# A change to a kernel

A Trainium2 kernel in raw Bass. Each change is traced through the code before it is run; then its result is given, and at the end why.

## The inputs

From the reference program:

~~~python
D_MODEL = 1024
BATCH = 1
SEQ = 2048
DEPTH = 1
DEC_BATCH = 1
DEC_SEQ = 256
PAST_LEN = 128
D_MIX = D_MODEL
D_HYENA = D_MIX // 2
HYENA_GROUPS = 8
HYENA_ORDER = 2
SHORT_CONV = 3
FILTER_BANDS = 16
FILTER_EMB = 1 + 2 * FILTER_BANDS
FILTER_HIDDEN = 64
N_DIR = 2
DECAY_MIN = -math.log(1e-2) / 1.5
DECAY_MAX = -math.log(1e-2) / 0.3
DECAY_SHIFT = 0.05
N_HEADS = 8
QK_NOPE = 64
QK_ROPE = 32
QK_HEAD = QK_NOPE + QK_ROPE
V_HEAD = 64
D_ATTN = N_HEADS * V_HEAD
Q_LORA = 256
KV_LORA = 128
ROPE_THETA = 10000.0
Q_BLOCK = 128
N_EXPERTS = 16
EC_CAPACITY = 2
D_EXPERT = 512
EPS = 1e-6
COL_HYENA = (HYENA_ORDER + 1) * D_HYENA
COL_Q = COL_HYENA + Q_LORA
COL_KV = COL_Q + KV_LORA
D_IN = COL_KV + QK_ROPE
kernel_name = "hymba_hyena_mla_ec_encoder"
~~~

The reference program's inputs, by name, type and shape:

~~~text
x_prompt: float32 [1, 2048, 1024]
x_sample: float32 [1, 256, 1024]
attn_norm: float32 [1, 1024]
w_in: float32 [1, 1024, 1952]
conv_w: float32 [1, 3, 1536]
conv_b: float32 [1, 1536]
filt_w1: float32 [1, 33, 64]
filt_b1: float32 [1, 64]
filt_w2: float32 [1, 64, 64]
filt_b2: float32 [1, 64]
filt_w3: float32 [1, 64, 2048]
filt_freq: float32 [1, 64]
filt_decay: float32 [1, 2, 2, 512]
hyena_bias: float32 [1, 2, 512]
q_a_norm: float32 [1, 256]
w_uq: float32 [1, 256, 768]
kv_a_norm: float32 [1, 128]
w_ukv: float32 [1, 128, 1024]
q_norm: float32 [1, 96]
k_norm: float32 [1, 96]
out_norm: float32 [1, 1024]
w_out: float32 [1, 1024, 1024]
mlp_norm: float32 [1, 1024]
w_router: float32 [1, 1024, 16]
w_gate: float32 [1, 16, 1024, 512]
w_up: float32 [1, 16, 1024, 512]
w_down: float32 [1, 16, 512, 1024]
~~~

## The kernel

This version passes the check below. Parts that the changes do not touch are left out, as marked.

~~~python
import math
from contextlib import ExitStack
# ... lines 3 to 9 stand in the diff
P = 128
D = 1024
KD = D // P
GROUPS = (2048, 256)
T = sum(GROUPS)
NT = T // P
NTP = GROUPS[0] // P
DH = 512
CH = 3 * DH
QL, KVL, RD = 256, 128, 32
CM = QL + KVL + RD
NH, ND, QH, VH = 8, 64, 96, 64
E_N, FE = 16, 512
FEAT, FH = 33, 64
N2 = 64
EPS = 1e-6
U_OFF = (1, GROUPS[0] + 3)
U_ROWS = T + 4
CAPS = tuple(2 * n // E_N for n in GROUPS)
def dft_tables(L):
    N = 2 * L
    N1, T1 = N // N2, L // N2
    J = P // T1
    q = np.arange(N1)
    k1 = np.where(q == 1, N1 // 2, q // 2)
    imag = (q > 1) & (q % 2 == 1)
    t1 = np.arange(T1)
    ang = 2 * np.pi * np.outer(t1, k1) / N1
    fwd = np.where(imag, -np.sin(ang), np.cos(ang))
    inv = fwd.T * np.where(q > 1, 2.0, 1.0)[:, None] / N
    first = np.zeros((2, J, T1, J // 2, N1))
    last = np.zeros((2, J // 2, N1, J, T1))
    for h in range(2):
        for jj in range(J // 2):
            first[h, h * (J // 2) + jj, :, jj, :] = fwd
# ... lines 45 to 71 left out
    return (first.reshape(2, P, P).transpose(1, 0, 2), last.reshape(2, P, P).transpose(1, 0, 2), spec)
def token_order(L):
    T1 = L // N2
    J = P // T1
    i, j, t1 = np.meshgrid(np.arange(N2 // J), np.arange(J), np.arange(T1), indexing="ij")
    return (64 * t1 + i * J + j).reshape(-1)
def feature_tables(L):
    f = np.float32
# ... lines 80 to 86 left out
def tables():
    out = {}
    pos = np.concatenate([np.arange(L, dtype=np.float32) for L in GROUPS])
    inv = np.float32(10000.0) ** (-np.arange(0, RD, 2, dtype=np.float32) / np.float32(RD))
    ang = (pos[:, None] * inv).astype(np.float32)
    out["rope"] = np.concatenate([np.cos(ang), np.cos(ang), -np.sin(ang), np.sin(ang)], 1)
    out["eye"] = np.eye(P)
    for g, L in enumerate(GROUPS):
        out[f"first{g}"], out[f"last{g}"], out[f"spec{g}"] = dft_tables(L)
        out[f"feats{g}"], out[f"negt{g}"], mask = feature_tables(L)
        out[f"mask{g}"] = np.broadcast_to(mask, (FH, L))
    return {"tab_" + k: np.ascontiguousarray(v, dtype=np.float32) for k, v in out.items()}
def in_pairs(eng, n, step):
    step(0, 0)
    step(1, 1)
    if n > 2:
        with eng.Fori(1, n // 2) as i:
# ... lines 104 to 111 left out
    def sem(name):
        TAKEN.append(nc.alloc_semaphore(prefix + name))
        return TAKEN[-1]
# ... lines 115 to 119 left out
def project(nc, io):
    with ExitStack() as ctx:
        def sb(name, shape, dt=F32):
            return ctx.enter_context(nc.sbuf_tensor(name, shape, dt))
        sem = semaphores(nc, ctx, "")
# ... lines 125 to 127 left out
        zero = sb("pj_zero", [4, CH])
# ... lines 129 to 157 left out
        def _(sp):
# ... lines 159 to 162 left out
            def load(t, b, src, again=False):
                if again:
                    sp.wait_ge(normed, t - 1)
                sp.dma_start(x[:, b, :], src).then_inc(x_in[b], 16)
            def store(t, b, row):
                sp.wait_ge(u_moved, 4 * t + 4)
                sp.dma_start(io["U"][bass.ds(row, P), :], u[:, b, 0:CH]).then_inc(u_out[b], 16)
                sp.dma_start(io["C"][rows(t), :], u[:, b, CH:]).then_inc(u_out[b], 16)
# ... lines 171 to 183 left out
        def _(pool):
            pool.memset(zero[:, :], 0.0).then_inc(zeroed, 1)
# ... lines 186 to 189 left out
            for n, r in enumerate(edges):
                pool.dma_start(io["U"][r:r + 1, :], zero[n:n + 1, :]).then_inc(pads, 16)
            def root(t, b):
# ... lines 193 to 195 left out
                pool.tensor_tensor(mse[:, b:b + 1], ms[:, b:b + 1], eps[:, 0:1], ALU.add).then_inc(with_eps, 1)
# ... lines 197 to 253 left out
        def _(dve):
            def norm(t, b):
# ... lines 256 to 258 left out
                dve.tensor_scalar(xn[:, b, :], x[:, b, :], rstd[:, b:b + 1], None, ALU.mult).then_inc(normed, 1)
# ... lines 260 to 267 left out
            for k in range(KD):
                dve.tensor_scalar(w[:, k, :], w[:, k, :], gain[:, k:k + 1], None, ALU.mult).then_inc(scaled, 1)
# ... lines 270 to 279 left out
def latent(nc, io):
    H2 = 2 * NH
    with ExitStack() as ctx:
        def sb(name, shape, dt=F32):
            return ctx.enter_context(nc.sbuf_tensor(name, shape, dt))
        sem = semaphores(nc, ctx, "lt_")
# ... lines 286 to 326 left out
        def _(sp):
# ... lines 328 to 330 left out
            sp.dma_start(gain[:, 0, :], io["q_norm"].to_broadcast([P, QH])).then_inc(wts, 16)
            sp.dma_start(gain[:, 1, :], io["k_norm"].to_broadcast([P, QH])).then_inc(wts, 16)
# ... lines 333 to 353 left out
        def _(pool):
# ... lines 355 to 357 left out
            def front(t, b):
# ... lines 359 to 361 left out
                pool.tensor_tensor(mse[:, b, :], ms[:, b, :], eps[:, 0:2], ALU.add).then_inc(with_eps, 1)
                pool.wait_ge(with_eps, t + 1)
                pool.tensor_tensor(rc[:, b, :], mse[:, b, :], mhalf[:, 0:2], ALU.pow).then_inc(have_rc, 1)
            def back(t, b):
                pool.wait_ge(summed, t + 1)
                pool.tensor_tensor(sse[:, :], ss[:, :], eps[:, :], ALU.add).then_inc(with_eps2, 1)
# ... lines 368 to 373 left out
        def _(act):
            def front(t, b):
# ... lines 376 to 380 left out
                act.activation(junk[:, :], c[:, b, 0:QL], ACT.Square, scale=QL ** -0.5,
                               accum_out=ms[:, b, 0:1]).then_inc(squared, 1)
                act.wait_ge(squared, 2 * t + 1)
                act.activation(junk[:, 0:KVL], c[:, b, QL:QL + KVL], ACT.Square, scale=KVL ** -0.5,
# ... lines 385 to 394 left out
                act.activation(qk[:, b, 0:NH, :], pQ[:, 0:NH * QH].rearrange("p (h d) -> p h d", h=NH),
                               ACT.Copy).then_inc(q_moved, 1)
                act.wait_ge(made, 2 * t + 2)
                act.activation(qk[:, b, NH:, 0:ND], pK[:, :, 0:ND], ACT.Copy).then_inc(k_moved, 1)
# ... lines 399 to 404 left out
                act.activation(sq[:, :, :], qk[:, b, :, :], ACT.Square, scale=QH ** -0.5).then_inc(heads_sq, 1)
            def back(t, b):
# ... lines 407 to 413 left out
                for n in range(4):
                    act.wait_ge(heads_turned, 4 * t + n + 1)
                    act.activation(hT[:, b, 4 * n:4 * n + 4, :], pH[n % 2][0:QH, :, :], ACT.Copy).then_inc(hT_ready, 1)
                act.wait_ge(hT_ready, 4 * t + 4)
                act.dma_start(io["QK"][:, :, rows(t)].rearrange("h d t -> d h t"), hT[:, b, :, :]).then_inc(out_done[b], 16)
                act.dma_start(io["V"][rows(t), :, :], v[:, b, :, :]).then_inc(out_done[b], 16)
# ... lines 420 to 423 left out
        def _(pe):
            pe.wait_ge(wts, WTS)
            pe.wait_ge(scaled, 3)
            def front(t, b):
# ... lines 428 to 436 left out
                for n0, n1 in ((0, 512), (512, NH * QH)):
# ... lines 438 to 446 left out
            def back(t, b):
                pe.wait_ge(roped, t + 1)
                for n in range(4):
                    if not (isinstance(t, int) and t == 0 and n < 2):
                        pe.wait_ge(hT_ready, 4 * t + n - 1)
                    for m in range(4):
                        last = pe.transpose(pH[n % 2][0:QH, m, :], qk[:, b, 4 * n + m, :], eye[:, :])
# ... lines 454 to 456 left out
        def _(dve):
            dve.wait_ge(wts, WTS)
            for k in range(2):
                dve.tensor_scalar(wq[:, k, :], wq[:, k, :], qan[:, k:k + 1], None, ALU.mult).then_inc(scaled, 1)
            dve.tensor_scalar(wkv[:, :], wkv[:, :], kvan[:, 0:1], None, ALU.mult).then_inc(scaled, 1)
            def front(t, b):
                dve.wait_ge(have_rc, t + 1)
                if not early(t):
                    dve.wait_ge(turned, t - 1)
                dve.tensor_scalar(cn[:, b, 0:QL], c[:, b, 0:QL], rc[:, b, 0:1], None, ALU.mult).then_inc(c_normed, 1)
                dve.tensor_scalar(cn[:, b, QL:], c[:, b, QL:QL + KVL], rc[:, b, 1:2], None, ALU.mult).then_inc(c_normed, 1)
                if not early(t):
                    dve.wait_ge(heads_turned, 4 * t - 4)
                dve.tensor_copy(qk[:, b, NH:, ND:], c[:, b, QL + KVL:].unsqueeze(1).to_broadcast([P, NH, RD])
                                ).then_inc(rope_moved, 1)
            def back(t, b):
                x = qk[:, b, :, :]
                turn = x[:, :, ND:]
                half = RD // 2
                dve.wait_ge(heads_sq, t + 1)
                if not (isinstance(t, int) and t == 0):
                    dve.wait_ge(with_eps2, t)
                dve.tensor_reduce(ss[:, :], sq[:, :, :], AX.X, ALU.add).then_inc(summed, 1)
                dve.wait_ge(have_rh, t + 1)
                dve.tensor_tensor(x, x, rh[:, :].unsqueeze(2).to_broadcast([P, H2, QH]), ALU.mult).then_inc(chain, 1)
                dve.wait_ge(chain, 6 * t + 1)
                for g in range(2):
                    dve.tensor_tensor(x[:, NH * g:NH * g + NH, :], x[:, NH * g:NH * g + NH, :],
                                      gain[:, g, :].unsqueeze(1).to_broadcast([P, NH, QH]), ALU.mult).then_inc(chain, 1)
                dve.wait_ge(chain, 6 * t + 3)
                cos, nsin, sin = (rope[:, b, n0:n1].unsqueeze(1).to_broadcast([P, H2, n1 - n0])
                                  for n0, n1 in ((0, RD), (RD, RD + half), (RD + half, 2 * RD)))
                dve.tensor_tensor(ra[:, :, :], turn, cos, ALU.mult).then_inc(chain, 1)
                dve.tensor_tensor(rb[:, :, 0:half], turn[:, :, half:], nsin, ALU.mult).then_inc(chain, 1)
                dve.tensor_tensor(rb[:, :, half:], turn[:, :, 0:half], sin, ALU.mult).then_inc(chain, 1)
# ... lines 492 to 497 stand in the diff
def attend_group(nc, io, g):
    L = GROUPS[g]
    g0 = sum(GROUPS[:g])
# ... lines 501 to 514 stand in the diff
        def ps(name, shape):
# ... lines 516 to 542 stand in the diff
                head(0, 0, True)
                head(1, 1, True)
            with eng.Fori(int(peel), NH // 2 - 1) as i:
                head(2 * i, 0, True)
# ... lines 547 to 615 stand in the diff
            def scores(h, b, n):
# ... lines 617 to 669 stand in the diff
                    dve.wait_ge(max_turned, h)
                dve.tensor_reduce(mx[:, :], mxs[:, :, :], AX.X, ALU.max).then_inc(max_ready, 1)
# ... lines 672 to 705 stand in the diff
def hyena(nc, io):
    for g in range(2):
        hyena_group(nc, io, g)
        clear_semaphores(nc)
def hyena_group(nc, io, g):
    L = GROUPS[g]
    T1 = L // N2
    J = P // T1
    NI = N2 // J
    N1 = 2 * T1
    with ExitStack() as ctx:
        def sb(name, shape, dt=F32):
            return ctx.enter_context(nc.sbuf_tensor(f"hy{g}_{name}", shape, dt))
        s = {"g": g, "PARTS": J if J < 16 else 1, "L": L, "T1": T1, "J": J, "NI": NI, "N1": N1,
             "h2T": sb("h2T", [FH, L]), "h2M": sb("h2M", [FH, L]),
             "acc": sb("acc", [P, 2, DH]), "rn": sb("rn", [P, DH]),
             "z": sb("z", [P, 3 * NI, DH]),
             "first": sb("first", [P, 2, P]), "last": sb("last", [P, 2, P]), "ones": sb("ones", [P, P])}
        filter_features(nc, io, s)
        short_convolution(nc, io, s)
        for order in range(2):
            filter_first_stage(nc, io, s, order)
            signal_first_stage(nc, io, s, order)
            spectrum_products(nc, io, s, order)
            last_stage(nc, io, s, order)
def stage_rows(x, N1):
    return x[0:N2 * N1, :].rearrange("(t b r) c -> b t r c", b=N1 // 2, r=2)
def token_rows(x, s):
    return x.rearrange("(t i j) c -> i j t c", i=s["NI"], j=s["J"])
def copy_parts(eng, s, tile, dram, sem, store=False):
    a, b = dram.shape[0], dram.shape[1]
    n = 1 if a >= 16 else a
    for m in range(n):
        part, whole = (tile, dram) if n == 1 else (tile[m * b:(m + 1) * b, :], dram[m])
        eng.dma_start(*((whole, part) if store else (part, whole))).then_inc(sem, 16)
def filter_features(nc, io, s):
    g, L = s["g"], s["L"]
    C = min(512, L)
    with ExitStack() as ctx:
        def sb(name, shape):
            return ctx.enter_context(nc.sbuf_tensor(f"ff{g}_{name}", shape, F32))
        sem = semaphores(nc, ctx, f"ff{g}_")
# ... lines 748 to 758 left out
        def _(sp):
            for dst, src in ((feats, io[f"tab_feats{g}"]), (mask, io[f"tab_mask{g}"]), (w1, io["filt_w1"][0]),
                             (w2, io["filt_w2"][0]), (b1, io["filt_b1"]), (b2, io["filt_b2"]), (fr, io["filt_freq"]),
                             (s["first"], io[f"tab_first{g}"]), (s["last"], io[f"tab_last{g}"])):
# ... lines 763 to 774 left out
        def _(dve):
            dve.memset(s["ones"][:, :], 1.0)
            for n, (_, _, b, out) in enumerate(layers):
# ... lines 778 to 780 left out
                dve.tensor_scalar(arg[:, :], pA[:, :], b[:, 0:1], fr[:, 0:1], ALU.add, ALU.mult).then_inc(chain, 1)
                dve.wait_ge(chain, STEPS * n + 1)
                dve.tensor_scalar(turns[:, :], arg[:, :], 1 / (2 * math.pi), ROUND, ALU.mult, ALU.add).then_inc(chain, 1)
                dve.wait_ge(chain, STEPS * n + 2)
                dve.tensor_scalar(turns[:, :], turns[:, :], ROUND, None, ALU.subtract).then_inc(chain, 1)
                for m, part in enumerate(TWO_PI):
                    dve.wait_ge(chain, STEPS * n + 3 + m)
                    dve.scalar_tensor_tensor(arg[:, :], turns[:, :], -part, arg[:, :], ALU.mult, ALU.add).then_inc(chain, 1)
# ... lines 789 to 791 left out
            dve.tensor_tensor(s["h2M"][:, :], s["h2T"][:, :], mask[:, :], ALU.mult).then_inc(masked, 1)
# ... lines 793 to 798 left out
def short_convolution(nc, io, s):
    g, L, NI, J = s["g"], s["L"], s["NI"], s["J"]
    with ExitStack() as ctx:
        def sb(name, shape):
            return ctx.enter_context(nc.sbuf_tensor(f"sc{g}_{name}", shape, F32))
        sem = semaphores(nc, ctx, f"sc{g}_")
# ... lines 805 to 813 left out
        def _(sp):
            for m in range(3):
                sp.dma_start(taps[:, m, :], io["conv_w"][0, m:m + 1, :].to_broadcast([P, CH])).then_inc(wts, 16)
            sp.dma_start(taps[:, 3, :], io["conv_b"].to_broadcast([P, CH])).then_inc(wts, 16)
        def load(eng, i, b):
            for m in range(3):
                copy_parts(eng, s, u[:, b, m, :], shifted[m][i], u_in[b])
        def in_tiles(eng, step):
            if NI > 2:
                with eng.Fori(0, NI // 2 - 1) as i:
# ... lines 824 to 837 left out
        def _(pool):
            pool.wait_ge(wts, 64)
            def step(i, b, more):
                pool.wait_ge(u_in[b], PARTS * (24 * i - 24 * b + 48))
                pool.tensor_tensor(u[:, b, 0, :], u[:, b, 0, :], taps[:, 0, :], ALU.mult).then_inc(scaled_pool, 1)
            in_tiles(pool, step)
        @block.vector
        def _(dve):
            dve.wait_ge(wts, 64)
            def step(i, b, more):
                dve.wait_ge(u_in[b], PARTS * (24 * i - 24 * b + 48))
                for m in (1, 2):
                    dve.tensor_tensor(u[:, b, m, :], u[:, b, m, :], taps[:, m, :], ALU.mult).then_inc(scaled, 1)
                dve.wait_ge(scaled, 2 * i + 2)
                dve.tensor_tensor(u[:, b, 1, :], u[:, b, 1, :], taps[:, 3, :], ALU.add).then_inc(summed, 1)
                dve.wait_ge(summed, 4 * i + 1)
                dve.tensor_tensor(u[:, b, 1, :], u[:, b, 1, :], u[:, b, 2, :], ALU.add).then_inc(summed, 1)
                dve.wait_ge(summed, 4 * i + 2)
                dve.wait_ge(scaled_pool, i + 1)
                dve.tensor_tensor(u[:, b, 1, :], u[:, b, 1, :], u[:, b, 0, :], ALU.add).then_inc(summed, 1)
# ... lines 858 to 862 left out
def filter_first_stage(nc, io, s, order):
    g, L, NI, N1 = s["g"], s["L"], s["NI"], s["N1"]
    with ExitStack() as ctx:
        def sb(name, shape):
            return ctx.enter_context(nc.sbuf_tensor(f"fs{g}{order}_{name}", shape, F32))
        sem = semaphores(nc, ctx, f"fs{g}{order}_")
# ... lines 869 to 898 left out
        def pairs(eng, step, lag=None):
# ... lines 900 to 914 left out
        def _(sp):
            for d in range(2):
                at = (2 * d + order) * DH
                sp.dma_start(w3[:, d, :], io["filt_w3"][0, :, at:at + DH]).then_inc(wts, 16)
                sp.dma_start(decay[:, d, :], io["filt_decay"][0, d, order:order + 1, :].to_broadcast([P, DH])).then_inc(wts, 16)
            sp.dma_start(negt[:, :], io[f"tab_negt{g}"]).then_inc(wts, 16)
        @block.gpsimd
        def _(pool):
            def step(i, b):
# ... lines 924 to 926 left out
                pool.tensor_tensor(sd[:, b, 0, :], tap[:, b, 0, :], tap[:, b, 1, :], ALU.add).then_inc(mixed, 1)
                pool.tensor_tensor(sd[:, b, 1, :], tap[:, b, 0, :], tap[:, b, 1, :], ALU.subtract).then_inc(mixed, 1)
            pairs(pool, step)
        @block.scalar
        def _(act):
            act.wait_ge(wts, 80)
            def step(i, b):
# ... lines 934 to 938 left out
                for d in range(2):
                    act.activation(win[:, b, d, :], decay[:, d, :], ACT.Exp, scale=negt[:, bass.ds(i, 1)]).then_inc(windows, 1)
# ... lines 941 to 980 left out
        def _(dve):
# ... lines 982 to 992 left out
            def lag(i, b):
                dve.wait_ge(sized, i + 1)
                dve.wait_ge(summed, i)
                dve.tensor_tensor(s["acc"][:, :, :], s["acc"][:, :, :], size[:, b, :, :], ALU.add).then_inc(summed, 1)
            pairs(dve, step, lag)
            dve.wait_ge(total, 1)
            dve.reciprocal(s["rn"][:, :], pA[0][:, :]).then_inc(total, 1)
# ... lines 1000 to 1003 left out
        sem = semaphores(nc, ctx, f"sf{g}{order}_")
# ... lines 1005 to 1032 left out
def spectrum_products(nc, io, s, order):
    g, N1 = s["g"], s["N1"]
    NB = N1 // 2
    with ExitStack() as ctx:
        def sb(name, shape):
            return ctx.enter_context(nc.sbuf_tensor(f"sp{g}{order}_{name}", shape, F32))
        def ps(name):
            return ctx.enter_context(nc.psum_tensor(f"sp{g}{order}_{name}", [P, DH], F32))
        sem = semaphores(nc, ctx, f"sp{g}{order}_")
# ... lines 1042 to 1055 left out
        def load(eng, n, r):
            k1 = {0: NB, 1: 0}.get(n, n - 1) if isinstance(n, int) else n - 1
            pair = 0 if isinstance(n, int) and n < 2 else n - 1
            eng.dma_start(tab[r][:, :, :], io[f"tab_spec{g}"][k1]).then_inc(step_in[r], 16)
            eng.dma_start(rows_in[r][:, :, :], src[pair]).then_inc(step_in[r], 16)
# ... lines 1061 to 1125 left out
        def _(dve):
            def step(n, r, b):
                for m in range(2):
# ... lines 1129 to 1132 left out
                    dve.tensor_tensor(pk[:, b, m, :], kk[:, b, m, :], pX[b][:, :], ALU.mult).then_inc(multiplied, 1)
            over_steps(dve, step, lambda n, r, b: None)
def last_stage(nc, io, s, order):
    g, L, NI, J = s["g"], s["L"], s["NI"], s["J"]
    g0 = sum(GROUPS[:g])
    with ExitStack() as ctx:
        def sb(name, shape):
            return ctx.enter_context(nc.sbuf_tensor(f"ls{g}{order}_{name}", shape, F32))
        sem = semaphores(nc, ctx, f"ls{g}{order}_")
# ... lines 1142 to 1155 left out
        def load(eng, i, b):
            eng.dma_start(gin[:, b, :, :], io["G"][rows(i, 2 * P), :].rearrange("(h p) c -> p h c", h=2)
                          ).then_inc(g_in[b], 16)
# ... lines 1159 to 1166 left out
        def _(sp):
            sp.dma_start(bias[:, :], io["hyena_bias"][0, order:order + 1, :].to_broadcast([P, DH])).then_inc(wts, 16)
# ... lines 1169 to 1194 left out
        def _(pool):
            pool.wait_ge(wts, 16)
            def step(i, b):
                if not early(i):
                    pool.wait_ge(chain, 3 * i - 4)
                pool.tensor_tensor(zb[:, b, :], tile_of(0, i), bias[:, :], ALU.mult).then_inc(biased, 1)
            in_pairs(pool, NI, step)
        @block.vector
        def _(dve):
            def step(i, b):
                dve.wait_ge(y_made, i + 1)
                dve.tensor_tensor(ynorm[:, b, :], s["rn"][:, :], pY[b][:, :], ALU.mult).then_inc(chain, 1)
                dve.wait_ge(chain, 3 * i + 1)
                dve.wait_ge(biased, i + 1)
                dve.tensor_tensor(ynorm[:, b, :], ynorm[:, b, :], zb[:, b, :], ALU.add).then_inc(chain, 1)
# ... lines 1210 to 1212 left out
                dve.tensor_tensor(out[:, b, :] if order == 1 else tile_of(0, i), ynorm[:, b, :], tile_of(1 + order, i),
                                  ALU.mult).then_inc(chain, 1)
            in_pairs(dve, NI, step)
def merge(nc, io):
    with ExitStack() as ctx:
        def sb(name, shape, dt=F32):
            return ctx.enter_context(nc.sbuf_tensor("mg_" + name, shape, dt))
        def ps(name, shape):
            return ctx.enter_context(nc.psum_tensor("mg_" + name, shape, F32))
        sem = semaphores(nc, ctx, "mg_")
# ... lines 1223 to 1235 left out
        x2 = sb("x2", [P, 2, D])
# ... lines 1237 to 1263 left out
        def load(eng, t, b):
            eng.dma_start(y[:, b, 0:DH], io["YH"][rows(t), :]).then_inc(t_in[b], 16)
            eng.dma_start(y[:, b, DH:], io["YA"][rows(t), :]).then_inc(t_in[b], 16)
            eng.dma_start(x[:, b, :], x_rows(t, ("x_prompt", "x_sample"))).then_inc(t_in[b], 16)
        @block.sync
        def _(sp):
            sp.dma_start(eye[:, :], io["tab_eye"]).then_inc(wts, 16)
            sp.dma_start(ogain[:, :], io["out_norm"]).then_inc(wts, 16)
            sp.dma_start(mgain[:, :], io["mlp_norm"].to_broadcast([P, D])).then_inc(wts, 16)
# ... lines 1273 to 1276 left out
        def _(pool):
# ... lines 1278 to 1280 left out
            def of_y(t, b):
# ... lines 1282 to 1284 left out
                pool.tensor_tensor(mye[:, b, :], my[:, b, :], eps[:, :], ALU.add).then_inc(eps_y, 1)
                pool.wait_ge(eps_y, t + 1)
                pool.tensor_tensor(ry[:, b, :], mye[:, b, :], mhalf[:, :], ALU.pow).then_inc(root_y, 1)
            def step(t, b):
# ... lines 1289 to 1293 left out
                pool.tensor_tensor(mxe[:, b:b + 1], mx[:, b:b + 1], eps[:, 0:1], ALU.add).then_inc(eps_x, 1)
# ... lines 1295 to 1299 left out
        def _(act):
            load(act, 0, 0)
            load(act, 1, 1)
            def square_y(t, b):
# ... lines 1304 to 1307 left out
                for h in range(2):
                    act.activation(junk_y[:, h * DH:(h + 1) * DH], y[:, b, h * DH:(h + 1) * DH], ACT.Square,
                                   scale=DH ** -0.5, accum_out=my[:, b, h:h + 1]).then_inc(squared, 1)
# ... lines 1311 to 1329 left out
            def step(t, b):
# ... lines 1331 to 1344 left out
                act.dma_start(x_rows(t, ("y_prompt", "y_sample")), x2[:, b, :]).then_inc(x2_out[b], 16)
# ... lines 1346 to 1400 left out
        def _(dve):
            def norm_y(t, b):
# ... lines 1403 to 1405 left out
                for h in range(2):
                    dve.tensor_scalar(yn[:, b, h * DH:(h + 1) * DH], y[:, b, h * DH:(h + 1) * DH], ry[:, b, h:h + 1],
                                      None, ALU.mult).then_inc(y_normed, 1)
            def step(t, b):
# ... lines 1410 to 1413 left out
                for h in range(2):
                    dve.tensor_tensor(x2[:, b, h * 512:(h + 1) * 512], x[:, b, h * 512:(h + 1) * 512],
                                      pU[:, h * 512:(h + 1) * 512], ALU.add).then_inc(added, 1)
# ... lines 1417 to 1424 left out
            for k in range(KD):
                dve.tensor_scalar(w[:, k, :], w[:, k, :], ogain[:, k:k + 1], None, ALU.mult).then_inc(scaled, 1)
            over_tiles(dve, step)
SLOT_TILES = ((0, 0, P), (0, P, P), (1, 0, CAPS[1]))
# ... lines 1429 to 1431 left out
        def sb(name, dt=F32):
            return ctx.enter_context(nc.sbuf_tensor("mo_" + name, [P, len(SLOT_TILES), E_N], dt))
# ... lines 1434 to 1436 left out
def choose(nc, io, chosen):
    assert CAPS[0] == 2 * P
    with ExitStack() as ctx:
        def sb(name, shape, dt=F32):
            return ctx.enter_context(nc.sbuf_tensor("ch_" + name, shape, dt))
        def ps(name, shape):
            return ctx.enter_context(nc.psum_tensor("ch_" + name, shape, F32))
        sem = semaphores(nc, ctx, "ch_")
# ... lines 1445 to 1457 left out
        inverted, eights = sem("summed"), sem("eights")
# ... lines 1459 to 1481 left out
        def _(act):
            act.wait_ge(chain, 2)
            act.activation(ex[:, :, :], ex[:, :, :], ACT.Exp).then_inc(exps, 1)
# ... lines 1485 to 1488 left out
        def _(dve):
            def step(ins, sem, n):
                ins.then_inc(sem, 1)
# ... lines 1492 to 1497 left out
            dve.tensor_reduce(tot[:, :], ex[:, :, :], AX.X, ALU.add).then_inc(inverted, 1)
            dve.wait_ge(inverted, 1)
# ... lines 1500 to 1505 left out
            for g, order in ((1, 1), (0, 2)):
                dve.wait_ge(aff_ready, order)
                rest = aff[:, sum(GROUPS[:g]):sum(GROUPS[:g + 1])]
# ... lines 1509 to 1525 left out
def experts(nc, io, chosen):
    NC = len(SLOT_TILES)
    FT = FE // P
    starts = [sum(n for _, _, n in SLOT_TILES[:c]) for c in range(NC)]
    with ExitStack() as ctx:
        def sb(name, shape, dt=F32):
            return ctx.enter_context(nc.sbuf_tensor("ex_" + name, shape, dt))
        def ps(name, shape):
            return ctx.enter_context(nc.psum_tensor("ex_" + name, shape, F32))
        sem = semaphores(nc, ctx, "ex_")
# ... lines 1536 to 1575 left out
        def _(sp):
# ... lines 1577 to 1580 left out
            def step(e, b):
                sp.wait_ge(up_made, FT * e + FT)
                load_gu(sp, e + 2, b)
                sp.wait_ge(y_made, NC * e + NC)
# ... lines 1585 to 1589 left out
        def _(pool):
            pool.memset(mark[:, :], 0.0).then_inc(ticks, 1)
            pool.wait_ge(ticks, 1)
            def tick(n):
                pool.wait_ge(ticks, n + 1)
                pool.tensor_tensor(mark[:, 1:2], mark[:, 0:1], mark[:, 0:1], ALU.add).then_inc(ticks, 1)
# ... lines 1596 to 1604 left out
            def step(e, b, more):
                if more:
                    gather(e + 1, 1 - b)
                if not (isinstance(e, int) and e == 0):
                    pool.wait_ge(scattered, 16 * NC * e)
                for c, (g, _, n) in enumerate(SLOT_TILES):
                    pool.wait_ge(y_ready, NC * e + c + 1)
                    tick((NC + 1) * e + 1 + more + c)
                    out = io[("y_prompt", "y_sample")[g]][0]
                    pool.indirect_dma_start(out=out, out_offset=bass.IndirectOffsetOnAxis(ap=now_s[b][0:n, c:c + 1], axis=0),
                                            in_=ys[b][c][0:n, :], in_offset=None, compute_op=ALU.add).then_inc(scattered, 16)
# ... lines 1616 to 1734 left out
def build(nc, io, phases=PHASES):
# ... lines 1736 to 1747 left out
    io = {name: nc.dram_tensor("in_" + name, laid_shape(name), F32, kind="ExternalInput").ap() for name in INPUTS}
    for name, a in tables().items():
        arrays[name] = a
        io[name] = nc.dram_tensor(name, a.shape, F32, kind="ExternalInput").ap()
    for name, shape in SCRATCH.items():
        io[name] = nc.dram_tensor("s_" + name, shape, F32, kind="Internal").ap()
    for name, L in (("y_prompt", GROUPS[0]), ("y_sample", GROUPS[1])):
        io[name] = nc.dram_tensor(name, (1, L, D), F32, kind="ExternalOutput").ap()
# ... lines 1756 to 1758 left out
~~~

## The check

Each version is built for the chip and then run in the instruction-level simulator with its race detector on. The run must end, and the outputs must be finite and agree with the reference within bounds. A version can fail by a data race, a semaphore race, a deadlock, NaN or inf, wrong values, a read of memory that it has not written, or a refusal by the build. The simulator fills memory that was never written with NaN and refuses most reads of bytes that still belong to an earlier tile.

## Change 1, to the kernel above

~~~diff
--- before.py
+++ after.py
@@ -3,7 +3,8 @@
 import numpy as np
 import concourse.bass as bass
 from concourse import mybir
-F32, BF16, I32, U32 = mybir.dt.float32, mybir.dt.bfloat16, mybir.dt.int32, mybir.dt.uint32
+F32, F16, BF16 = mybir.dt.float32, mybir.dt.float16, mybir.dt.bfloat16
+I32, U32 = mybir.dt.int32, mybir.dt.uint32
 ALU = mybir.AluOpType
 ACT = mybir.ActivationFunctionType
 AX = mybir.AxisListType
@@ -492,6 +493,7 @@
                 dve.wait_ge(chain, 6 * t + 6)
                 dve.tensor_tensor(turn, ra[:, :, :], rb[:, :, :], ALU.add).then_inc(roped, 1)
             pipelined(dve, front, back)
+MAX_UNIT = 32.0
 def attend(nc, io):
     for g in range(2):
         attend_group(nc, io, g)
@@ -501,14 +503,22 @@
     QB = min(512, L)
     NQ, KT, QT = L // QB, L // P, L // P
     NS = NQ * KT
-    MC = min(1024, L)
-    MS = L // MC
-    SLOTS = QT * MS
+    LONG = NS > 8
+    LAG = 2 if LONG else 1
+    CW = min(512, L)
+    NC = L // CW
+    SLOTS = QT * NC
     TQ = QB // P
-    slot_at = [12 + j * 3 // 2 if NS > SLOTS else 0 for j in range(SLOTS)]
-    turn_at = NS - 3 if NS > SLOTS else 0
+    VC = 1 + 3 * VH
+    VC2 = 1 + 2 * VH
+    split_at = [1 + j // 2 if LONG else 0 for j in range(4 * NC)]
+    slot_at = [10 + j * 47 // SLOTS if LONG else 0 for j in range(SLOTS)]
+    turn_at = 58 if LONG else 0
+    load_at = 14 if LONG else 0
+    norm_at = 3 if LONG else 0
+    store_at = 9 if LONG else 1
+    v_at = [1, 3, 5, 7] if LONG else [1, 1, 1, 1]
     scale = QH ** -0.5
-    VW = P
     with ExitStack() as ctx:
         def sb(name, shape, dt=F32):
             return ctx.enter_context(nc.sbuf_tensor(f"at{g}_{name}", shape, dt))
@@ -516,27 +526,34 @@
             return ctx.enter_context(nc.psum_tensor(f"at{g}_{name}", shape, F32))
         sem = semaphores(nc, ctx, f"at{g}_")
         eye = sb("eye", [P, P])
-        q = [sb(f"q{b}", [QH + 1, L]) for b in range(2)]
-        k = [sb(f"k{b}", [QH + 1, L]) for b in range(2)]
-        v = [sb(f"v{b}", [P, KT, VW]) for b in range(2)]
-        qh = sb("qh", [QH, L], BF16)
-        kh = sb("kh", [QH, L], BF16)
-        mxs = sb("mxs", [P, QT, MS])
+        q, k, v = sb("q", [QH, L]), sb("k", [QH, L]), sb("v", [P, KT, VH])
+        q1 = [sb(f"q1{b}", [QH + 1, L], F16) for b in range(2)]
+        k1 = [sb(f"k1{b}", [QH + 1, L], F16) for b in range(2)]
+        q2 = [sb(f"q2{b}", [QH, L], F16) for b in range(2)]
+        k2 = [sb(f"k2{b}", [QH, L], F16) for b in range(2)]
+        vv = [sb(f"vv{b}", [P, KT, VC], BF16) for b in range(2)]
+        zero = sb("zero", [P, 1])
+        vr = sb("vr", [P, KT, VH])
+        mxs = sb("mxs", [P, QT, NC])
         mx = sb("mx", [P, QT])
-        nmx = sb("nmx", [QT, P])
-        prob = [sb(f"prob{r}", [P, QB]) for r in range(4)]
+        nmx = sb("nmx", [QT, P], F16)
+        pf = sb("pf", [P, 4, QB])
+        p1 = [sb(f"p1{r}", [P, QB], F16) for r in range(4)]
+        p2 = [sb(f"p2{r}", [P, QB], F16) for r in range(4)]
         rec = sb("rec", [P, 2, TQ])
+        osum = sb("osum", [P, 2, TQ, VH])
         o = sb("o", [P, 2, QT, VH])
-        pM = [ps(f"pM{r}", [P, MC]) for r in range(2)]
+        pM = [ps(f"pM{r}", [P, 512]) for r in range(2)]
         pS = [ps(f"pS{r}", [P, 512]) for r in range(2)]
-        pO = [ps(f"pO{r}", [P, 512]) for r in range(2)]
+        pO = [ps(f"pO{r}", [P, 2, 512]) for r in range(2)]
         consts, ready = sem("consts"), sem("ready")
-        head_in = [sem(f"head_in{b}") for b in range(2)]
-        cast, slot_made, slot_max = sem("cast"), sem("slot_made"), sem("slot_max")
-        max_ready, max_turned, max_moved, max_in = sem("max_ready"), sem("max_turned"), sem("max_moved"), sem("max_in")
-        p_free, pS_free, o_free = sem("p_free"), sem("pS_free"), sem("o_free")
-        s_made, inverted = sem("s_made"), sem("inverted")
-        pM_free, o_stored = sem("pM_free"), [sem(f"o_stored{b}") for b in range(2)]
+        qk_in, v_in, split, v_split = sem("qk_in"), sem("v_in"), sem("split"), sem("v_split")
+        slot_made, max_ready, max_turned, max_moved, max_in = (
+            sem("slot_made"), sem("max_ready"), sem("max_turned"), sem("max_moved"), sem("max_in"))
+        p_free, pS_free, o_free, pM_free = sem("p_free"), sem("pS_free"), sem("o_free"), sem("pM_free")
+        s_made, even_done, odd_done = sem("s_made"), sem("even_done"), sem("odd_done")
+        inverted = sem("inverted")
+        o_stored = [sem(f"o_stored{b}") for b in range(2)]
         block = ctx.enter_context(nc.Block())
         def over_heads(eng, head, peel=False):
             if peel:
@@ -547,69 +564,103 @@
                 head(2 * i + 1, 1, True)
             head(NH - 2, 0, True)
             head(NH - 1, 1, False)
-        def load(eng, h, b):
-            eng.dma_start(q[b][0:QH, :], io["QK"][h, :, g0:g0 + L]).then_inc(head_in[b], 16)
-            eng.dma_start(k[b][0:QH, :], io["QK"][h + NH, :, g0:g0 + L]).then_inc(head_in[b], 16)
-            eng.dma_start(v[b][:, :, 0:VH], io["V"][g0:g0 + L, h, :].rearrange("(k p) d -> p k d", p=P)).then_inc(head_in[b], 16)
+        def load(eng, h):
+            eng.dma_start(q[:, :], io["QK"][h, :, g0:g0 + L]).then_inc(qk_in, 16)
+            eng.dma_start(k[:, :], io["QK"][h + NH, :, g0:g0 + L]).then_inc(qk_in, 16)
+            eng.dma_start(v[:, :, :], io["V"][g0:g0 + L, h, :].rearrange("(k p) d -> p k d", p=P)).then_inc(v_in, 16)
+        def rest(eng, h, b, n):
+            r = (b * NS + n) % 4
+            eng.wait_ge(p_free, NS * h + n + 1)
+            eng.wait_ge(pS_free, NS * h + n + 3)
+            eng.tensor_tensor(p2[r][:, :], pf[:, r, :], p1[r][:, :], ALU.subtract).then_inc(
+                odd_done if n % 2 else even_done, 1)
         @block.sync
         def _(sp):
             sp.dma_start(eye[:, :], io["tab_eye"]).then_inc(consts, 16)
-            load(sp, 0, 0)
+            load(sp, 0)
             def put_max(h, b):
                 sp.wait_ge(max_moved, h + 1)
-                sp.dma_start(q[b][QH:QH + 1, :], nmx[:, :]).then_inc(max_in, 16)
+                sp.dma_start(q1[b][QH:QH + 1, :], nmx[:, :]).then_inc(max_in, 16)
             with sp.Fori(0, NH // 2) as i:
                 put_max(2 * i, 0)
                 put_max(2 * i + 1, 1)
             sp.wait_ge(max_in, 16 * NH)
         @block.gpsimd
         def _(pool):
+            pool.memset(zero[:, :], 0.0).then_inc(ready, 1)
+            pool.wait_ge(ready, 1)
             for b in range(2):
-                pool.memset(k[b][QH:QH + 1, :], 1.0).then_inc(ready, 1)
-                pool.wait_ge(ready, 3 * b + 1)
-                pool.memset(v[b][:, :, VH:VH + 1], 1.0).then_inc(ready, 1)
-                pool.wait_ge(ready, 3 * b + 2)
-                pool.memset(v[b][:, :, VH + 1:], 0.0).then_inc(ready, 1)
-                pool.wait_ge(ready, 3 * b + 3)
+                pool.memset(k1[b][QH:QH + 1, :], MAX_UNIT).then_inc(ready, 1)
+                pool.wait_ge(ready, 2 * b + 2)
+                pool.memset(vv[b][:, :, 0:1], 1.0).then_inc(ready, 1)
+                pool.wait_ge(ready, 2 * b + 3)
+            def split_v(h, b, m):
+                parts = vv[b][:, :, 1:].rearrange("p k (s d) -> p s k d", s=3)
+                pool.wait_ge(v_split, 4 * h + m) if m else pool.wait_ge(v_in, 16 * h + 16)
+                nil = zero[:, :].unsqueeze(2).to_broadcast([P, KT, VH])
+                if m == 0:
+                    ins = pool.tensor_tensor(parts[:, 0, :, :], v[:, :, :], nil, ALU.add)
+                elif m == 1:
+                    ins = pool.tensor_tensor(vr[:, :, :], v[:, :, :], parts[:, 0, :, :], ALU.subtract)
+                elif m == 2:
+                    ins = pool.tensor_tensor(parts[:, 1, :, :], vr[:, :, :], nil, ALU.add)
+                else:
+                    ins = pool.tensor_tensor(parts[:, 2, :, :], vr[:, :, :], parts[:, 1, :, :], ALU.subtract)
+                ins.then_inc(v_split, 1)
             def store(h, b):
                 pool.wait_ge(o_free, NQ * h + NQ + 2)
                 pool.dma_start(io["YA"][g0:g0 + L, bass.ds(h * VH, VH)].rearrange("(k p) d -> p k d", p=P),
                                o[:, b, :, :]).then_inc(o_stored[b], 16)
-            with pool.Fori(0, NH // 2) as i:
-                store(2 * i, 0)
-                store(2 * i + 1, 1)
+            def head(h, b, more):
+                for n in range(NS):
+                    if n % 2:
+                        rest(pool, h, b, n)
+                    if more:
+                        for m in range(4):
+                            if v_at[m] == n:
+                                if m == 0:
+                                    pool.wait_ge(p_free, NS * h + 4)
+                                split_v(h + 1, 1 - b, m)
+                    if n == store_at and not (isinstance(h, int) and h == 0):
+                        store(h - 1, 1 - b)
+            for m in range(4):
+                split_v(0, 0, m)
+            over_heads(pool, head, peel=True)
+            store(NH - 1, 1)
             for b in range(2):
                 pool.wait_ge(o_stored[b], 16 * NH // 2)
         @block.scalar
         def _(act):
             act.sem_inc(pS_free, 2)
+            act.wait_ge(split, 4 * NC)
+            act.wait_ge(v_split, 4)
+            load(act, 1)
             def head(h, b, more):
                 for n in range(NS):
                     r = b * NS + n
                     act.wait_ge(s_made, NS * h + n + 1)
                     act.wait_ge(p_free, NS * h + n + 1)
-                    act.activation(prob[r % 4][:, :], pS[r % 2][:, 0:QB], ACT.Exp, scale=scale).then_inc(pS_free, 1)
-                    if n == min(3, NS - 1) and more:
-                        act.wait_ge(p_free, NS * h + 4)
-                        load(act, h + 1, 1 - b)
+                    act.activation(pf[:, r % 4, :], pS[r % 2][:, 0:QB], ACT.Exp, scale=scale)
+                    act.activation(p1[r % 4][:, :], pS[r % 2][:, 0:QB], ACT.Exp, scale=scale).then_inc(pS_free, 1)
+                    if n == load_at and more and not (isinstance(h, int) and h == NH - 2):
+                        act.wait_ge(split, 4 * NC * h + 8 * NC)
+                        act.wait_ge(v_split, 4 * h + 8)
+                        load(act, h + 2)
             over_heads(act, head)
         @block.tensor
         def _(pe):
             pe.sem_inc(p_free, 4)
             pe.wait_ge(consts, 16)
-            pe.wait_ge(ready, 6)
-            def slot(h, j):
+            pe.wait_ge(ready, 5)
+            def slot(h, b, j):
                 if j == 0:
-                    pe.wait_ge(cast, 2 * h + 2)
+                    pe.wait_ge(split, 4 * NC * h + 2 * NC)
                     if not (isinstance(h, int) and h == 0):
                         pe.wait_ge(max_moved, h)
                 pe.wait_ge(pM_free, SLOTS * h + j + 1)
-                for c in range(0, MC, 512):
-                    n = min(512, MC)
-                    at = (j % MS) * MC + c
-                    last = pe.matmul(pM[j % 2][:, c:c + n], qh[:, (j // MS) * P:(j // MS + 1) * P], kh[:, at:at + n],
-                                     start=True, stop=True)
-                last.then_inc(slot_made, 1)
+                at = (j % NC) * CW
+                pe.matmul(pM[j % 2][:, 0:CW], q1[b][0:QH, (j // NC) * P:(j // NC + 1) * P], k1[b][0:QH, at:at + CW],
+                          start=True, stop=True).then_inc(slot_made, 1)
             def turn_max(h):
                 pe.wait_ge(max_ready, h + 1)
                 pe.transpose(pM[0][0:QT, 0:P], mx[:, :], eye[:, :]).then_inc(max_turned, 1)
@@ -617,53 +668,67 @@
                 r = b * NS + n
                 qb, kt = n // KT, n % KT
                 if n == 0:
-                    pe.wait_ge(head_in[b], 24 * h - 24 * b + 48)
+                    pe.wait_ge(split, 4 * NC * h + 4 * NC)
                     pe.wait_ge(max_in, 16 * h + 16)
                 pe.wait_ge(pS_free, NS * h + n + 1)
-                pe.matmul(pS[r % 2][:, 0:QB], k[b][:, kt * P:(kt + 1) * P], q[b][:, qb * QB:(qb + 1) * QB],
-                          start=True, stop=True).then_inc(s_made, 1)
+                keys, queries = slice(kt * P, (kt + 1) * P), slice(qb * QB, (qb + 1) * QB)
+                pe.matmul(pS[r % 2][:, 0:QB], k1[b][:, keys], q1[b][:, queries], start=True, stop=False)
+                pe.matmul(pS[r % 2][:, 0:QB], k1[b][0:QH, keys], q2[b][:, queries], start=False, stop=False)
+                pe.matmul(pS[r % 2][:, 0:QB], k2[b][:, keys], q1[b][0:QH, queries], start=False, stop=True
+                          ).then_inc(s_made, 1)
             def values(h, b, n):
-                r = b * NS + n
+                r = (b * NS + n) % 4
                 qb, kt = n // KT, n % KT
                 o_at = (b * NQ + qb) % 2
-                pe.wait_ge(pS_free, NS * h + n + 3)
+                pe.wait_ge(odd_done if n % 2 else even_done, NS // 2 * h + n // 2 + 1)
+                if n == 0:
+                    pe.wait_ge(v_split, 4 * h + 4)
                 if kt == 0:
                     pe.wait_ge(o_free, NQ * h + qb + 1)
                 for t in range(TQ):
-                    last = pe.matmul(pO[o_at][:, t * VW:(t + 1) * VW], prob[r % 4][:, t * P:(t + 1) * P],
-                                     v[b][:, kt, :], start=(kt == 0 and t == 0), stop=(kt == KT - 1),
-                                     skip_group_check=True)
+                    for part, cols in ((p1, VC), (p2, VC2)):
+                        last = pe.matmul(pO[o_at][:, t // 2, (t % 2) * VC:(t % 2) * VC + cols],
+                                         part[r][:, t * P:(t + 1) * P], vv[b][:, kt, 0:cols],
+                                         start=(kt == 0 and t % 2 == 0 and part is p1), stop=(kt == KT - 1),
+                                         skip_group_check=True)
                 last.then_inc(p_free, 1)
             def head(h, b, more):
                 for n in range(NS):
-                    if n + 1 < NS:
-                        scores(h, b, n + 1)
+                    if n + LAG < NS:
+                        scores(h, b, n + LAG)
                     elif more:
-                        scores(h + 1, 1 - b, 0)
+                        scores(h + 1, 1 - b, n + LAG - NS)
                     values(h, b, n)
                     if more:
                         for j in range(SLOTS):
                             if slot_at[j] == n:
-                                slot(h + 1, j)
+                                slot(h + 1, 1 - b, j)
                         if n == turn_at:
                             turn_max(h + 1)
             for j in range(SLOTS):
-                slot(0, j)
+                slot(0, 0, j)
             turn_max(0)
-            scores(0, 0, 0)
+            for n in range(LAG):
+                scores(0, 0, n)
             over_heads(pe, head)
         @block.vector
         def _(dve):
             dve.sem_inc(pM_free, 2)
             dve.sem_inc(o_free, 2)
-            def casts(h, b):
-                dve.wait_ge(head_in[b], 24 * h - 24 * b + 48)
-                dve.tensor_copy(qh[:, :], q[b][0:QH, :]).then_inc(cast, 1)
-                dve.tensor_copy(kh[:, :], k[b][0:QH, :]).then_inc(cast, 1)
+            def split_qk(h, b, j):
+                first, (x, x1, x2) = j < 2 * NC, ((q, q1[b], q2[b]), (k, k1[b], k2[b]))[j % 2]
+                c = slice((j // 2 % NC) * CW, (j // 2 % NC + 1) * CW)
+                if j == 0:
+                    dve.wait_ge(qk_in, 32 * h + 32)
+                if first:
+                    dve.tensor_copy(x1[0:QH, c], x[:, c]).then_inc(split, 1)
+                else:
+                    dve.wait_ge(split, 4 * NC * h + j - 2 * NC + 1)
+                    dve.tensor_tensor(x2[:, c], x[:, c], x1[0:QH, c], ALU.subtract).then_inc(split, 1)
             def slot(h, j):
                 dve.wait_ge(slot_made, SLOTS * h + j + 1)
-                ins = dve.tensor_reduce(mxs[:, j // MS, j % MS:j % MS + 1], pM[j % 2][:, :], AX.X, ALU.max)
-                ins.then_inc(pM_free, 1)
+                dve.tensor_reduce(mxs[:, j // NC, j % NC:j % NC + 1], pM[j % 2][:, 0:CW], AX.X, ALU.max
+                                  ).then_inc(pM_free, 1)
             def join(h):
                 dve.wait_ge(pM_free, SLOTS * h + SLOTS + 2)
                 if not (isinstance(h, int) and h == 0):
@@ -672,34 +737,48 @@
                 dve.wait_ge(max_turned, h + 1)
                 if not (isinstance(h, int) and h == 0):
                     dve.wait_ge(max_in, 16 * h)
-                dve.tensor_scalar(nmx[:, :], pM[0][0:QT, 0:P], -1.0, None, ALU.mult).then_inc(max_moved, 1)
+                dve.tensor_scalar(nmx[:, :], pM[0][0:QT, 0:P], -1.0 / MAX_UNIT, None, ALU.mult).then_inc(max_moved, 1)
             def normalise(h, b, qb):
                 o_at = (b * NQ + qb) % 2
                 dve.wait_ge(p_free, NS * h + KT * (qb + 1) + 4)
                 if qb == 0 and not early(h):
                     dve.wait_ge(o_stored[b], 8 * h - 8 * b)
-                both = pO[o_at][:, 0:TQ * VW].rearrange("p (t d) -> p t d", t=TQ)
-                dve.reciprocal(rec[:, o_at, :], both[:, :, VH]).then_inc(inverted, 1)
-                dve.wait_ge(inverted, NQ * h + qb + 1)
-                dve.tensor_tensor(o[:, b, qb * TQ:(qb + 1) * TQ, :], both[:, :, 0:VH],
+                tiles = max(1, TQ // 2)
+                sums = pO[o_at][:, 0:tiles, 0:(TQ // tiles) * VC].rearrange("p a (t d) -> p a t d", d=VC)
+                shape = lambda x: x.rearrange("p (a t) d -> p a t d", a=tiles)
+                dve.reciprocal(rec[:, o_at, :].rearrange("p (a t) -> p a t", a=tiles), sums[:, :, :, 0]).then_inc(inverted, 1)
+                for a in range(tiles):
+                    dve.tensor_reduce(osum[:, o_at, a * (TQ // tiles):(a + 1) * (TQ // tiles), :],
+                                      sums[:, a, :, 1:].rearrange("p t (s d) -> p t d s", s=3), AX.X, ALU.add
+                                      ).then_inc(inverted, 1)
+                dve.wait_ge(inverted, (tiles + 1) * (NQ * h + qb + 1))
+                dve.tensor_tensor(o[:, b, qb * TQ:(qb + 1) * TQ, :], osum[:, o_at, :, :],
                                   rec[:, o_at, :].unsqueeze(2).to_broadcast([P, TQ, VH]), ALU.mult).then_inc(o_free, 1)
             def head(h, b, more):
-                if more:
-                    casts(h + 1, 1 - b)
                 for n in range(NS):
+                    if n % 2 == 0:
+                        rest(dve, h, b, n)
+                    if n % KT == norm_at:
+                        if n >= KT:
+                            normalise(h, b, n // KT - 1)
+                        elif not (isinstance(h, int) and h == 0):
+                            normalise(h - 1, 1 - b, NQ - 1)
                     if more:
+                        for j in range(4 * NC):
+                            if split_at[j] == n:
+                                split_qk(h + 1, 1 - b, j)
                         for j in range(SLOTS):
                             if slot_at[j] == n:
                                 slot(h + 1, j)
                         if n == turn_at:
                             join(h + 1)
-                    if n % KT == KT - 1:
-                        normalise(h, b, n // KT)
-            casts(0, 0)
+            for j in range(4 * NC):
+                split_qk(0, 0, j)
             for j in range(SLOTS):
                 slot(0, j)
             join(0)
             over_heads(dve, head, peel=True)
+            normalise(NH - 1, 1, NQ - 1)
 TWO_PI = (6.28125, 0.0019340515136718750, 2 * math.pi - 6.28125 - 0.0019340515136718750)
 ROUND = 1.5 * 2.0 ** 23
 PI_BELOW = 3.1415925
~~~

### Trace

1. Diff order:
- Header: adds `F16` and `MAX_UNIT = 32.0`.
- Constants: `LAG`, `CW`, `NC`, `VC`, `VC2` and the tables `split_at`, `slot_at`, `turn_at`, `load_at`, `norm_at`, `store_at`, `v_at`, each with a LONG and a short form.
- Buffers: single fp32 `q`, `k`, `v`; fp16 `q1`, `k1`, `q2`, `k2`, `p1`, `p2`; bf16 `vv`; `pf`, `vr`, `zero`, `osum`. `pM` shrinks and `pO` grows to two banks each.
- Semaphores: `qk_in`, `v_in`, `split`, `v_split`, `even_done`, `odd_done` replace `head_in`, `cast`, `slot_max`.
- Engines: sync loads head 0; pool does memsets, value splits, odd residues and stores; act does two exps and the later loads; PE does three score matmuls and split values; DVE does q/k splits, even residues and a later normalise.

2. Space. PSUM: `pM` 2 banks, `pS` 2, `pO` 2 x 2 = 4, total 8 of 8. For L=2048, SBUF per partition is about 99 KB, far below the limit. In `pO`, two tiles occupy 2*193 = 386 columns, under 512.

3. PSUM groups. Does `start` for t=2 destroy t=0? t=0 and t=1 sit in bank `t // 2` = 0, t=2 and t=3 in bank 1. At kt=0, p1 for t=0 clears the bank; p2 for t=0 adds over columns 0..128; p1 for t=1 finds clear bits at 193..385 and overwrites. This is the one-first-flag idiom the Trainium skill's PSUM page describes. The sums are right.

4. First writes. `ready`: zero gives 1, then k1 2, vv 3, k1 4, vv 5; PE waits 5. Row QH of `q1` comes from the `nmx` DMA, fp16 on both sides, so no cast. `vv` columns 1.. come from `split_v`, and `values` at n=0 waits `v_split` 4h+4. `q2` and `k2` are covered by `split` 4*NC*h + 4*NC in `scores`. Every new name is written before it is read.

5. The scaled maximum. `nmx` holds -max/32 and the `k1` row holds 32, so the product is -max with fp16 rounding. That shift is common to numerator and denominator, and it cancels.

6. Two exps, one increment: can `pf` be read early? Only the `p1` activation increments `pS_free`. The Trainium skill states ScalarE's queue is strict FIFO; both accesses go in order, and `rest` waits n+3, met by exp n of `p1`. The page speaks of the queue, not outright of completion, so a small doubt remains.

7. Slot reuse in `pf`, `p1`, `p2`. Exp n waits `p_free` NS*h+n+1; the initial value is 4, so values n-4 has finished. That followed `even_done` or `odd_done`, which followed the read of `pf`. Ordered.

8. Group 0 schedule (NS=64, NC=4, SLOTS=64). `split_at` runs 1..8, `v_at` is 1,3,5,7, `load_at` is 14, `slot_at` runs 10..56, `turn_at` is 58. At act n=14, `split` must reach 16h+32 and `v_split` 4h+8. DVE issues its splits by n=8 and pool its by n=7, each needing at most exp 8 or 7, already executed. The loads therefore proceed.
PE runs scores(n+2) before values(n). Scores m waits for exp m-2, so scores(2) needs only exp 0. At n=62 PE starts scores(h+1, 0), whose maximum was joined at 58. Normalise for qb=0 is at DVE n=19, needing `p_free` for 16 tiles; PE needs that `o_free` only at n=32. No cycle appears.

9. Group 0 overwrites. DVE writes `q1[1-b]` for head h+1 at n=1, after `rest` n=0 waited for exp(h,0), hence for scores(h,0) and the PE scores before it. Pool writes `vv[1-b]` after `p_free` NS*h+4, meaning all values of head h-1 are done. The single `q` and `v` are reloaded only after both splits of the next head, so `qk_in` and `v_in` never have two heads in flight. `o[b]` waits `o_stored`. In `normalise`, `inverted` gains 3 per call with tiles=2, matching `(tiles + 1)`. All ordered.

10. Group 1 constants. L=256, QB=256, NQ=1, KT=2, NS=2, NC=1, SLOTS=2, LONG false. So `load_at` = 0, `v_at` = [1, 1, 1, 1], `split_at` all 0, `store_at` = 1. Does act at n=0 wait for something that needs exp 1?

11. Act, head 0. Before the loop: `pS_free` = 2, `split` reaches 4, `v_split` reaches 4, and load 1 is issued. At n=0 both exps run and `pS_free` = 3. Then `n == load_at`, more is True and h is not NH-2, so `act.wait_ge(split, 4 * NC * h + 8 * NC)` wants 8 and `act.wait_ge(v_split, 4 * h + 8)` wants 8. Exp 1 lies behind these waits.

12. Pool, head 0. The prologue made `v_split` 4. At n=0 there is no residue, no split and no store. At n=1 the first statement is `rest(pool, h, b, n)`, with `eng.wait_ge(pS_free, NS * h + n + 3)` = 4. The four `split_v(1, 1, m)` calls come after it in program order. No other engine increments `v_split`, and only act increments `pS_free`.

13. Can the DVE supply either? DVE n=0 does `rest` with `pS_free` 3, then the four q/k splits, so `split` reaches 8 and act's first wait passes. The second cannot: `pS_free` stays at 3 while act waits for `v_split` 8, and `v_split` stays at 4 while pool waits for `pS_free` 4. The cycle is closed on every schedule. PE stalls as well, since values(1) needs `odd_done`.

14. Remaining places. The three score matmuls share a contraction height per operand pair (97, 96, 96). The fp16 by bf16 matmul is a pair on which the Trainium skill does not say anything prohibiting or allowing; that is a small risk of an earlier refusal. The reduce read of `sums` has four dimensions and a single PSUM input.

15. Weighing: group 0 traces clean apart from small doubts on dtype mixing and the unsignalled exp. Group 1's first head should stop with act waiting on `v_split` and pool waiting on `pS_free`, independent of timing. The forecast is a hang.

Verdict before the run: it deadlocks (chance of passing: 4 in 100).

### Result

The version deadlocked.

~~~text
DeadlockException: Deadlock detected!
simulate(): machine quiescent with 24 timeline(s) still parked — deadlock:
  core 0 I-10406: parked on SemWait { wait: SyncWait { sync_type: semaphore, id: 171, ant_name: Some("at1_max_moved"), wait_mode: sem_ge_reg, wait_value: None, wait_reg: Some("SP_tmp_10403") }, receive_overhead_ns: 0 }
  core 0 I-10436: parked on SemWait { wait: SyncWait { sync_type: semaphore, id: 174, ant_name: Some("at1_pS_free"), wait_mode: sem_ge_imm, wait_value: Some(4), wait_reg: None }, receive_overhead_ns: 35 }
  core 0 I-10780: parked on SemWait { wait: SyncWait { sync_type: semaphore, id: 179, ant_name: Some("at1_odd_done"), wait_mode: sem_ge_reg, wait_value: None, wait_reg: Some("PE_tmp_10734") }, receive_overhead_ns: 29 }
  core 0 I-10921: parked on SemWait { wait: SyncWait { sync_type: semaphore, id: 174, ant_name: Some("at1_pS_free"), wait_mode: sem_ge_imm, wait_value: Some(5), wait_reg: None }, receive_overhead_ns: 7 }
[cut]
~~~

## Trying a fix

Steps 11 to 13 found it. Of the printed waits on `at1_pS_free`, 4 is pool's `rest` at h=0, n=1 and 5 is DVE's at h=1, n=0; PE is parked on `at1_odd_done`. Act's line is likely cut. The short `load_at` must follow exp 1.

~~~diff
--- before.py
+++ after.py
@@ -515,5 +515,5 @@
     slot_at = [10 + j * 47 // SLOTS if LONG else 0 for j in range(SLOTS)]
     turn_at = 58 if LONG else 0
-    load_at = 14 if LONG else 0
+    load_at = 14 if LONG else 1
     norm_at = 3 if LONG else 0
     store_at = 9 if LONG else 1
~~~

In group 1 act now raises `pS_free` to 2h+4 before it waits for `v_split` 4h+8, so pool can finish `rest` and its four splits. They need the load of h+1, issued one head earlier, and values of h-1, already finished. DVE's splits need only exp 0. Counts and space are unchanged. A hidden race, or fp16 accuracy, remains possible, but group 0 had already run to its end. Chance of passing: 88 in 100.

The patched version passed the check.

The pass confirms `load_at` 1. It cures the fault: exp 1 now precedes act's waits, and pool can split. Moving the short `v_at` to 0 would also break the cycle (not run). "DVE's splits need only exp 0" is false: they need `qk_in`, and from h=1 `normalise(h - 1)`. Load 1 is issued before the loop. The patched version was not run on a chip.

## Why change 1 failed

The rule comes from the code: an engine's later instruction cannot supply a wait that precedes it. Before the change, the load stood at `n == min(3, NS - 1)`, which is after the last exp when `NS` is 2. It waited for `p_free` `NS * h + 4`, which the values of head h-1 complete, so nothing it needed lay behind it. A chip would hang too (not run); the Trainium skill's page on debugging hangs lists unsatisfiable semaphore waits as a cause.

The trace in hindsight. The trace's forecast of a deadlock was right, and steps 11 to 13 decided it.

Step 2 gives "about 99 KB"; the listed group 0 buffers add up to 97,444 bytes per partition, far below the limit either way.

The first run reached `at1` semaphores, so the build accepted the fp16 by bf16 pair doubted in step 14, and group 0 did not deadlock, as step 8 held. The doubt of step 6 about the first exp's missing increment drew no report in either run, and the patched version keeps those lines; for the chip this settles nothing.

To carry over. When a schedule table has a special short form, run each engine's first head at that size in program order. Check that no wait placed at a step needs work that another engine does only after waiting for a later step of this engine, directly or through further engines.
